# A change to a kernel

A Trainium2 kernel in raw Bass. Each change is traced through the code before it is run; then its result is given, and at the end why.

## The inputs

From the reference program:

~~~python
D_MODEL = 1024
BATCH = 1
SEQ = 512
DEPTH = 2
MLA_HEADS = 8
MLA_Q_LORA = 256
MLA_KV_LORA = 128
MLA_NOPE = 64
MLA_ROPE = 32
MLA_V = 64
MLA_WIDTH = MLA_HEADS * MLA_V
DIFF_HEADS = 4
DIFF_HEAD_DIM = 64
DIFF_WIDTH = DIFF_HEADS * 2 * DIFF_HEAD_DIM
DIFF_ROT = DIFF_HEAD_DIM // 4
ROPE_THETA = 500000.0
Q_BLOCK = 128
DEEPNORM_ALPHA = (2 * DEPTH) ** 0.25
DEEPNORM_BETA = (8 * DEPTH) ** -0.25
LN_EPS = 1e-5
RMS_EPS = 1e-6
IN_SPLITS = (MLA_Q_LORA, MLA_KV_LORA, MLA_ROPE, MLA_WIDTH,
             DIFF_WIDTH, DIFF_WIDTH, DIFF_WIDTH, DIFF_WIDTH, 2 * D_MODEL)
IN_COLS = sum(IN_SPLITS)
SSM_WIDTH = 512
SSM_GROUP = 16
SSM_GROUPS = SSM_WIDTH // SSM_GROUP
SSM_STATE = 64
LOG_DT_MIN = math.log(1e-3)
LOG_DT_MAX = math.log(1e-1)
ATTN_HEADS = 8
HEAD_DIM = 64
ATTN_WIDTH = ATTN_HEADS * HEAD_DIM
D_FF = 2816
FFN_RES = 0.5
N_SUB = 3
IN_WIDTH = SSM_WIDTH + 3 * ATTN_WIDTH + ATTN_HEADS + 2 * D_MODEL
_drawn_inputs = setup_inputs
def setup_inputs(seed=0):
    out = dict(first_inputs(seed))
    for name, value in second_inputs(seed + 1).items():
        if name != "x":
            out[name + "_2"] = value
    return out
def setup_inputs(seed=0):
    import zlib
    import numpy as np
    out = dict(_drawn_inputs(seed))
    spreads = {}
    factors = {'g_q': 8.0,
     'w_q_up': 3.417,
     'g_kv': 8.0,
     'w_kv_up': 3.075,
     'diff_lambda': 2.829,
     'g_diff': 8.0,
     'w_branch_a': 3.06,
     'b_merge': 8.0,
     'mod_b_2': 2.9,
     'norm_pre_2': 4.306,
     'norm_post_2': 5.621,
     'ssm_a_re_2': 200.0,
     'ssm_a_im_2': 65.64,
     'ssm_log_dt_2': 80.832,
     'ssm_b_re_2': 118.52,
     'ssm_b_im_2': 114.736,
     'ssm_c_re_2': 126.632,
     'ssm_c_im_2': 125.856}
    for name, (base, spread) in spreads.items():
        noise = np.random.default_rng([zlib.crc32(name.encode()), seed]).standard_normal(out[name].shape)
        drawn = base * np.exp(spread * noise) if base else spread * noise
        out[name] = __import__('jax').numpy.asarray(drawn.astype(out[name].dtype))
    for name, factor in factors.items():
        out[name] = (out[name] * factor).astype(out[name].dtype)
    return out
~~~

## The kernel

This version passes the check below. Parts that the changes do not touch are left out, as marked.

~~~python
import math
import numpy as np
import concourse.bass as bass
from concourse import mybir
from contextlib import ExitStack
F32 = mybir.dt.float32
F32R = mybir.dt.float32r
ALU = mybir.AluOpType
ACT = mybir.ActivationFunctionType
AX = mybir.AxisListType
P = 128
D = 1024
T = 512
DEPTH = 2
KT = D // P
TT = T // P
HA, QL, KVL, NOPE, ROPE, VH = 8, 256, 128, 64, 32, 64
# ... lines 18 to 26 left out
C_KR = QL + KVL
C_GA = C_KR + ROPE
C_QD = C_GA + AW
C_KD = C_QD + DW
C_VD = C_KD + DW
C_GB = C_VD + DW
C_G = C_GB + DW
RING = 4
BLK = 1024
SW, SG, SN, SP_ = 512, 16, 16, 64
NG = SW // SG
# ... lines 38 to 45 left out
CH = 8
NC = T // CH
# ... lines 48 to 56 left out
def rotary_table(rot, places, offsets):
    half = rot // 2
# ... lines 59 to 68 left out
def constants():
    ca, sa, ra = rotary_table(ROPE, P, [NOPE])
    cd, sd, rd = rotary_table(ROT, P, [0, DH])
    mask = np.where(np.arange(P)[None, :] <= np.arange(P)[:, None], 0.0, -1e30).astype(np.float32)
# ... lines 73 to 79 left out
class Ring:
    def __init__(self, raw, hi, lo):
        self.raw, self.hi, self.lo = raw, hi, lo
    def signals(self, sem):
        own = Ring(self.raw, self.hi, self.lo)
        own.load = [sem(f"w_load{s}") for s in range(RING)]
        own.hi_done, own.lo_done, own.used = sem("w_hi_done"), sem("w_lo_done"), sem("w_used")
# ... lines 87 to 96 left out
def fetch(sp, ring, n, s, src):
# ... lines 98 to 100 left out
    dst = ring.raw[s][:, 0:k * c].rearrange("p (k c) -> p k c", k=k)
# ... lines 102 to 120 left out
def values(nc, pe, ring, b0, xh, xl, out, after=None):
# ... lines 122 to 142 left out
        last = nc.tensor.matmul(out[r, 0:P], weight, x[:, g * P:(g + 1) * P], start=start, stop=stop)
# ... lines 144 to 147 left out
        last = nc.tensor.matmul(out[:, g * P:(g + 1) * P], one_row, r, start=True, stop=True)
# ... lines 149 to 151 left out
        last = nc.tensor.matmul(out[:, t * P:(t + 1) * P], r[:, t:t + 1].broadcast_to([P, P]), ident, start=True, stop=True)
    return last
def first_block(nc, block, mem, consts, own, prev, after, bank, xT, xh, xl, l, w_in, g_q, w_q_up, g_kv, w_kv_up,
                diff_lambda, g_diff, w_branch_a, w_branch_b, b_merge, w_out, ln_gamma, ln_beta,
                lam_dram, c, mod_w, mod_cols, x_dram, tables, big):
    ident, rot_a, rot_d, rope_dram, ones, eps = consts
# ... lines 158 to 177 left out
    SG = mem("SG", [P, 2 * TT, T], F32)
# ... lines 179 to 230 left out
    B_QD, B_KD, B_UP, B_VD, B_GA, B_GB, B_F = 4, 8, 12, 16, 20, 24, 28
# ... lines 232 to 255 left out
    per = {B_VD: 2, B_VD + 1: 2, B_VD + 2: 2, B_VD + 3: 3, B_GA: 3, B_GA + 1: 2, B_GA + 2: 2}
# ... lines 257 to 262 left out
    FIRST_CH, HALF = 16, 8
# ... lines 264 to 268 left out
    before = [max((d for d in range(i) if slot_of[d] is not None and slot_of[d] == slot_of[i]), default=-1) for i in range(NCH)]
    load_at, at = [], 0
    for i in range(NCH):
# ... lines 272 to 274 left out
        first = B_VD + 2 if i < 3 else B_VD + 9 if i < FIRST_CH else B_GB + 8
        at = max(at, first if before[i] < 0 else chunk_at[before[i]] + 9)
# ... lines 277 to 287 left out
    def hold(label, b):
        turn[label] = (b, used[b])
        used[b] += 1
# ... lines 291 to 299 left out
    for label, b in (("sum_lat", 4), ("rkr", 6), ("root_q", 5), ("root_kv", 7)):
# ... lines 301 to 346 left out
    for i, label in enumerate(order):
# ... lines 348 to 354 left out
    for i, label in enumerate(order):
# ... lines 356 to 358 left out
    for label, b in ((("mod", NGR - 5), 4), (("mod", NGR - 4), 5), (("out", 4), 6), (("mod", NGR - 3), 7), (("out", 5), 4),
                     (("mod", NGR - 2), 5), (("out", 6), 6), (("out", 7), 7), (("mod", NGR - 1), 4), ("near", 0), ("mean", 1), ("square", 2),
                     ("rstd", 3), ("moved", 5)):
        hold(label, b)
    own.used, own.end, own.spreads, own.s_spread = used, B_END, 2 + HD, s_spread
# ... lines 364 to 366 left out
    def free(pe, label):
        b, k = turn[label]
        if k:
            pe.wait_ge(evac[b], k)
        elif prev is not None:
            pe.wait_ge(prev.evac[b], prev.used[b])
        return bank[b]
    def held(label):
        return bank[turn[label][0]]
    def read(ins, label):
        return ins.then_inc(evac[turn[label][0]], 1)
    def wait_read(eng, label):
        b, k = turn[label]
        eng.wait_ge(evac[b], k + 1)
# ... lines 381 to 389 left out
    def _(sp):
        def source(n):
            if n < B_UP:
                first = ([0, P, 2 * P, C_KR - NOPE] + [C_QD + m * P for m in range(4)] + [C_KD + m * P for m in range(4)])[n]
# ... lines 394 to 400 left out
            kind, m = filler(n)
            ap, first = {"ga": (w, C_GA), "gb": (w, C_GB), "g1": (w, C_G), "g2": (w, C_G + D),
                         "ba": (wba, 0), "bb": (wbb, 0), "out": (wo, 0)}[kind]
            return ap[:, :, first + m * P:first + (m + 1) * P]
        def modulation(i):
            slot, first = slot_of[i], i // 4 * 512
# ... lines 407 to 421 left out
        def half(h):
# ... lines 423 to 429 left out
        if prev is None:
            sp.dma_start(tables[:, :], big[:, :]).then_inc(s_tab, 16)
            for i in range(4):
                part = slice(i * 256, i * 256 + 256)
# ... lines 434 to 473 left out
    def _(pe):
# ... lines 475 to 506 left out
        nc.tensor.matmul(free(pe, "lam")[:, 0:4 * DH], ones[0:1, 3, :], lp[0:1, :], start=True, stop=True).then_inc(s_vect, 1)
# ... lines 508 to 517 left out
        def swap(i, src, rot, rows=slice(0, P)):
            out = free(pe, ("r", i))
            nc.tensor.matmul(out[rows, :], rot[rows, rows], src, start=True, stop=True).then_inc(s_rotated, 1)
        for s in range(4):
            n = B_QD + s
            product(free(pe, ("qd", s)), n, s, KT, xh, xl).then_inc(ring.used, 1)
            if s == 0:
# ... lines 525 to 527 left out
                token_sums(nc, b[:, 4:8], (sq[:, 2, :],), ones[:, 1, 0:1]).then_inc(s_sums, 1)
# ... lines 529 to 531 left out
            if s == 2:
                pe.wait_ge(s_root, 1)
                for i, label in enumerate(("root_q", "root_kv")):
                    spread(nc, free(pe, label), lat_r[:, 4 * i:4 * i + 4], ident).then_inc(s_spread, 1)
# ... lines 536 to 577 left out
        def fill(n):
            kind, m = filler(n)
# ... lines 580 to 584 left out
            product(free(pe, (kind, m)), n, n % 4, kt, x, x_lo).then_inc(ring.used, 1)
# ... lines 586 to 648 left out
        def sums_d(h):
            out = free(pe, ("sumd", h))
            pe.wait_ge(s_sqd, h + 1)
            token_sums(nc, out, (sqd[:, h, :],), ones[:, 1, 0:1]).then_inc(s_sums, 1)
        def root_d(h):
            out = free(pe, ("rootd", h))
            pe.wait_ge(s_root, 2 + h)
            spread(nc, out, head_r[:, 4 * h:4 * h + 4], ident).then_inc(s_spread, 1)
# ... lines 657 to 702 left out
        def tile_sums(m):
# ... lines 704 to 709 left out
            packed_sums(nc, square, lnq[m % 4][:, :], ones[:, 2, 0:32], m == 0, m == KT - 1).then_inc(
                s_stat if m == KT - 1 else s_lsq, 1)
        for m in range(4, KT):
# ... lines 713 to 715 left out
            for k in range(KT):
                if m == 4 and k == 2:
                    nc.tensor.matmul(free(pe, "near"), ones[:, 1, :], xT[:, 0, :], start=True, stop=True).then_inc(s_stat, 1)
# ... lines 719 to 725 left out
        packed_spread(nc, free(pe, "rstd"), lstd[:, :], ident).then_inc(s_spread, 1)
        pe.wait_ge(s_root, 3 + HD)
        packed_spread(nc, free(pe, "moved"), lmean[:, :], ident).then_inc(s_spread, 1)
    @block.scalar
    def _(act):
# ... lines 731 to 733 left out
        def copy(dst, label, src, scale=1.0):
            read(nc.scalar.activation(dst, src, ACT.Copy, scale=scale), label)
        if prev is None:
            for i in range(KT):
                act.wait_ge(s_xturn, i + 1)
                nc.scalar.activation(xh[:, i, :], held(("in", i)), ACT.Copy).then_inc(s_xhi, 1)
# ... lines 740 to 752 left out
        nc.scalar.activation(lat_r[:, :], held("sum_lat")[:, 0:8], ACT.Sqrt, bias=eps[:, 0:1]).then_inc(s_std, 1)
# ... lines 754 to 756 left out
        for q, dst, b0, scale in (("qd", QD, B_QD, DH ** -0.5), ("kd", KD, B_KD, 1.0)):
# ... lines 758 to 762 left out
        nc.scalar.activation(KTr[NOPE:QK, :, :], krT[NOPE:QK, None, :].broadcast_to([ROPE, HA, T]), ACT.Copy).then_inc(s_krb, 1)
# ... lines 764 to 782 left out
        for s in range(4):
            act.wait_ge(ring.used, B_GA + s + 1)
            nc.scalar.activation(SG[:, s, :], held(("ga", s))[:, :], ACT.Tanh, scale=0.5).then_inc(s_th, 1)
# ... lines 786 to 815 left out
        def root_of(h):
            act.wait_ge(s_sums, 3 + h)
            nc.scalar.activation(head_r[:, 4 * h:4 * h + 4], held(("sumd", h))[:, 0:4], ACT.Sqrt, bias=eps[:, 1:2]).then_inc(s_std, 1)
        def gate(n):
            kind, m = filler(n)
            act.wait_ge(ring.used, n + 1)
            if kind == "gb":
                nc.scalar.activation(SG[:, 4 + m, :], held((kind, m))[:, :], ACT.Tanh, scale=0.5).then_inc(s_th, 1)
# ... lines 824 to 868 left out
        nc.scalar.activation(lstd[:, :], lvar[:, :], ACT.Sqrt, bias=eps[:, 2:3]).then_inc(s_std, 1)
        for m in range(KT):
            act.wait_ge(s_norm, m + 1)
            nc.scalar.activation(xT[:, m, :], xT[:, m, :], ACT.Identity, bias=vcol[:, V_LB + m:V_LB + m + 1]).then_inc(s_final, 1)
            if after is not None:
                act.wait_ge(s_final, m + 1)
                nc.scalar.activation(xh[:, m, :], xT[:, m, :], ACT.Copy).then_inc(s_high, 1)
# ... lines 876 to 878 left out
    def _(dve):
# ... lines 880 to 925 left out
        for i, label in enumerate(("root_q", "root_q", "root_kv")):
# ... lines 927 to 1033 left out
        def taken(n):
            kind, m = filler(n)
# ... lines 1036 to 1058 left out
        for t in range(4):
            wait_read(dve, ("o", t))
            split_dve(nc, dve, step, YAh[:, t, :], YAl[:, t, :], SG[:, t, :]).then_inc(s_ya, 1)
# ... lines 1062 to 1181 left out
    "y_cross", "mean_ready", "root_ready", "root_spread", "tanh", "hidden", "m_in", "gate_out0",
    "gate_out1", "gate_in0", "gate_in1", "y_sum", "dve_step", "tables", "pre_std", "post_ready", "scaled", "new_mean",
    "h_high", "y_added", "out_turned", "out_written")
# ... lines 1185 to 1191 stand in the diff
    def __init__(self, nc, ctx, ring, tag, layer, mixer):
        Signals.__init__(self, nc, ctx, ring, tag)
        self.s = {x: self.sem(x) for x in SECOND_SIGNALS}
        self.s.update(mixer)
        self.since = {x: n * layer for x, n in MIXER_SIGNALS.items()}
        self.bank_used = None
# ... lines 1198 to 1204 stand in the diff
    GP = NG // 2
    V_MB, V_NP, V_NQ, V_FB, NV = 0, 72, 96, 120, 121
    vrow = mem("vrow2", [P, P], F32)
# ... lines 1208 to 1211 left out
    prow = mem("prow", [P, P], F32)
    pcol = mem("pcol", [P, 3, GP], F32)
    ldt = mem("ldt", [P, 2], F32)
# ... lines 1215 to 1237 left out
    mem.at = big
# ... lines 1239 to 1241 left out
    Cr, Ci = mem("Cr", [P, GP, 9, SG], F32), mem("Ci", [P, GP, 9, SG], F32)
    Kn = mem("Kn", [P, CH, P], F32)
    Btr, Bti = mem("Btr", [P, GP, P], F32), mem("Bti", [P, GP, P], F32)
    Mt = mem("Mt", [P, NG, P], F32)
# ... lines 1246 to 1251 left out
        return dict(over="vcol2", skip=64 * i) if i < 8 else dict(over="ones", skip=64 * i)
    small = {x: mem(x, [P, GP], mybir.dt.int32 if x == "ki" else F32, **home(x)) for x in places}
    small.update((x, mem(x, [P, GP], F32)) for x in ("rho", "u_r", "u_i", "v_r", "v_i"))
# ... lines 1255 to 1257 left out
    mem.at = big
    fwide = mem("fwide", [P, KT, P], F32, over="VT")
    fwh, fwl = mem("fwh", [P, KT, P], F32R, over="Kn"), mem("fwl", [P, KT, P], F32R, over="VT", skip=4 * KT * P)
    half = 4 * GP * NC
    T1r, T1i = mem("T1r", [P, GP, P], F32, over="Mt"), mem("T1i", [P, GP, P], F32, over="Mt", skip=4 * GP * P)
    ct = [mem(f"ct{i}", [P, GP, CH, SG], F32, over=x) for i, x in enumerate(("Btr", "Bti"))]
    ccol = mem("ccol", [P, 2, GP, SG], F32, over="Mt")
    crow = mem("crow", [P, 2, 4, 2, SP_], F32, over="Mt", skip=4096)
    z1, z2 = (mem(x, [P, GP, NC // 2], F32, over="Mt", skip=8192 + i * half // 2) for i, x in enumerate(("z1", "z2")))
    tt_ = [mem(f"tt{i}", [P, GP, P], F32, over="Btr", skip=i * 4 * GP * P) for i in range(2)]
    U = mem("U", [P, NG, NC], F32, over="us")
# ... lines 1269 to 1275 stand in the diff
    gtv = gt[:, :, :].rearrange("p t (c s) -> p t s c", s=CH)
    stg = [mem(f"stg{i}", [P, T], F32, over=x) for i, x in enumerate(("Br", "rstd"))]
    gr = [mem(f"gr{i}", [P, T], F32, over="us", skip=4 * T * i) for i in range(4)]
    PTr = [mem(f"PT2{i}", [P, TT, P], F32, over="Btr", skip=half + i * 16 * P) for i in range(2)]
    oh, ol = mem("oh", [P, 4, T], F32R, over="Cr"), mem("ol", [P, 4, T], F32R, over="Ci")
    MH, ML = mem("MH2", [P, KT, T], F32R, over="QT2"), mem("ML2", [P, KT, T], F32R, over="Mt")
# ... lines 1282 to 1286 left out
    def hold(label, b):
        turn[label] = (b, used[b])
        used[b] += 1
# ... lines 1290 to 1300 left out
    for label, b in (("sq0", 7), ("ysq0", 6), ("ycr0", 5), ("post0", 4), ("pre1", 7)):
# ... lines 1302 to 1324 left out
        hold(("g", f), f % 4 if f < NFA - 2 else f - NFA + 8)
    NI = HF * TT
    NS = NI // 2
# ... lines 1328 to 1340 stand in the diff
    for m in range(KT):
        for i, x in enumerate(("zv", "zg", "ab")):
            hold((x, m), 3 * (m % 2) + i)
    for m in range(KT):
        hold(("mo", m), m % 4)
    for label, b in (("sq1", 7), ("ysq1", 6), ("ycr1", 5), ("post1", 4), ("pre2", 7)):
# ... lines 1347 to 1356 left out
        for label, b in (("sq2", 7), ("ysq2", 6), ("ycr2", 5), ("post2", 4), ("pre3", 7)):
            hold(label, b)
    own.bank_used = used
# ... lines 1360 to 1367 left out
    def free(pe, label):
        b, k = turn[label]
        if k:
            pe.wait_ge(evac[b], k)
        elif prev is not None:
            pe.wait_ge(prev.evac[b], prev.bank_used[b])
        return bank[b]
    def held(label):
        return bank[turn[label][0]]
    def read(ins, label):
        return ins.then_inc(evac[turn[label][0]], 1)
    def wait_read(eng, label):
        b, k = turn[label]
        eng.wait_ge(evac[b], k + 1)
# ... lines 1382 to 1400 left out
    fin = [ffn_w_in[bass.ds(l, 1), i].rearrange("a (k p) c -> p (a k) c", p=P) for i in range(2)]
    fout = [ffn_w_out[bass.ds(l, 1), i].rearrange("a (k p) c -> p (a k) c", p=P) for i in range(2)]
    def rows(ap, layer):
        if len(ap.shape) == 3:
            return ap[bass.ds(layer, 1)].rearrange("a i (k c) -> (a i k) c", c=P)
        return ap[bass.ds(layer, 1)].rearrange("a (k c) -> (a k) c", c=P)
    @block.sync
    def _(sp):
        def parameters():
            sp.dma_start(prow[0:GP, :], a_re[bass.ds(l, 1)].rearrange("a (g h) p -> (a g) (h p)", h=2)).then_inc(s["params_in"], 16)
            sp.dma_start(prow[GP:2 * GP, :], a_im[bass.ds(l, 1)].rearrange("a (g h) p -> (a g) (h p)", h=2)).then_inc(s["params_in"], 16)
            sp.dma_start(ldt[2 * GP:3 * GP, :], log_dt[bass.ds(l, 1)].rearrange("a (g h) -> (a g) h", h=2)).then_inc(s["params_in"], 16)
            for dst, ap in ((Br, b_re), (Bi, b_im)):
                sp.dma_start(dst[:, :, :], ap[bass.ds(l, 1)].rearrange("a (g h) p n -> (h p) (a g) n", h=2)).then_inc(s["params_in"], 16)
            with nc.allow_non_contiguous_dma(reason="eight columns and eight numbers"):
                sp.dma_start(fw[:, :, :], mix[:, :, M_F:M_F + HF]).then_inc(s["params_in"], 16)
            for a in range(4):
                own = ssm_d[bass.ds(l, 1)].rearrange("a (q j h m) -> a q j h m", q=2, j=CH, h=2)[:, a % 2, :, a // 2, :]
                sp.dma_start(dmat[32 * a:32 * a + SG, :, :], own.broadcast_to([SG, CH, SG])).then_inc(s["params_in"], 16)
        def ffn(sub):
            def hidden(i):
                for b in range(4):
                    col = i * (2 * P) + (b // 2 * P + b % 2 * FF)
                    cols = bass.ds(col, P) if not isinstance(i, int) else slice(col, col + P)
# ... lines 1425 to 1458 left out
        for i, ap in enumerate((c_re, c_im)):
            for d in range(2):
                sp.dma_start(crow[:, i, :, d, :], ap[bass.ds(l, 1)].rearrange("a (t g) m p -> (g m) (a t) p", t=4)).then_inc(s["c_rows"], 16)
# ... lines 1462 to 1465 left out
        sp.dma_start(u_dram.rearrange("(t p) c -> p t c", p=P), us[:, :, :, :].rearrange("p t s c -> p t (s c)")).then_inc(s["u_out"], 16)
        for b in range(4):
            fetch(sp, ring, B_V + b, b, mix[:, 2 * b:2 * b + 2, M_V:M_V + SW])
        sp.wait_ge(s["u_out"], since["u_out"] + 16)
        uv = u_dram.rearrange("(g n) (s c) -> n s g c", n=SG, s=CH)
        for t in range(CH):
            sp.dma_start(U[t * SG:(t + 1) * SG, :, :], uv[:, t, :, :]).then_inc(s["u_in"], 16)
        def taps(*steps):
            for t in steps:
                for a in range(4):
                    to = Mt[t * SG:(t + 1) * SG, :, 0:(CH - t) * SG].rearrange("p (q j h) c -> p q j h c", q=2, h=2)[:, a % 2, :, a // 2, :]
                    sp.dma_start(to, Kn[32 * a:32 * a + SG, :, t * SG:P]).then_inc(s["m_in"], 16)
        for f in range(10):
            gate(f)
        sp.wait_ge(s["m_cleared"], since["m_cleared"] + 1)
        sp.wait_ge(s["skip_added"], since["skip_added"] + 4)
        for i in range(4):
            taps(2 * i, 2 * i + 1)
            gate(10 + i)
        for f in (14, 15):
# ... lines 1486 to 1497 stand in the diff
            sp.wait_ge(*kept(f))
        for m in range(2, KT):
# ... lines 1500 to 1506 left out
            for v in range(2):
                sp.dma_start(gr[m % 2 * 2 + v][:, :], g_dram[2 * (KT - 1 - m) + v]).then_inc(s[f"gate_in{m % 2}"], 16)
# ... lines 1509 to 1521 left out
    def _(pool):
# ... lines 1523 to 1534 left out
        nc.gpsimd.memset(Mt[:, :, :].rearrange("p g c -> p (g c)"), 0.0).then_inc(s["m_cleared"], 1)
# ... lines 1536 to 1539 left out
    def _(pe):
# ... lines 1541 to 1543 left out
        def product(out, n, b, kt, x, x_lo, wait=None, off=0, k0=0, total=None, at=0):
            wh, wl = weights(n, b)
            total = total or kt
            for k in range(kt):
                if wait is not None:
                    pe.wait_ge(wait, at + k0 + k + 1)
# ... lines 1550 to 1553 left out
        def products(labels, n0, x, x_lo, at, banks=None):
            banks = banks or [free(pe, label) for label in labels]
            order = [(k, b) for k in range(KT - 2) for b in range(4)] + [(k, b) for b in range(4) for k in (KT - 2, KT - 1)]
            for k, b in order:
                if b == 0:
                    pe.wait_ge(s["h_split"], at + k + 1)
# ... lines 1560 to 1598 left out
        def turn_vectors(label, to):
            pe.wait_ge(to["vectors_in"], 64)
            nc.tensor.transpose(free(pe, label)[:, 0:NV], vrow[0:NV, :], ident[0:NV, 0:NV]).then_inc(to["vectors_turned"], 1)
        if prev is None:
            turn_vectors("vec", s)
        def ffn(sub):
# ... lines 1605 to 1619 left out
            for m in range(KT):
                pe.wait_ge(evac[m % 2], m // 2 + turn[f"out{sub}"][m % 2])
                for b in range(4):
                    n = 4 * m + (B_OF[sub] + b)
                    if sub == m == 0 and b == 2:
                        pe.wait_ge(s["dt_spread"], since["dt_spread"] + 1)
                        out = free(pe, "prow")
                        nc.tensor.transpose(out[:, 0:3 * GP], prow[0:3 * GP, :], ident[0:3 * GP, 0:3 * GP]).then_inc(s["vectors_turned"], 1)
# ... lines 1628 to 1636 left out
        for i, label in enumerate(("crow_r", "crow_i")):
# ... lines 1638 to 1644 left out
        pe.wait_ge(s["f_split"], since["f_split"] + 1)
# ... lines 1646 to 1664 left out
        for i in range(2):
            out = free(pe, ("kt", i))
            for j in range(4 * i, 4 * i + 4):
                o = out[:, j % 4 * P:(j % 4 + 1) * P]
                for a in (0, 2, 1, 3):
                    gp, h = a % 2 * 8 + j, a // 2
                    r, to = slice(h * SP_, h * SP_ + SP_), slice(32 * a, 32 * a + 32)
# ... lines 1672 to 1676 left out
        for i in range(8):
            src = (T1r, T1i)[i // 4]
# ... lines 1679 to 1688 left out
        for part, label in ((Btr, "xr"), (Bti, "xi")):
            for i in range(2):
                out = free(pe, (label, i))
                for g8 in range(8):
                    gp = 8 * i + g8
                    for h in range(2):
                        r = slice(h * SP_, (h + 1) * SP_)
                        last = nc.tensor.matmul(out[r, g8 * NC:(g8 + 1) * NC], part[:, gp, r], U[:, 2 * gp + h, :], start=True, stop=True)
                last.then_inc(s["injected"], 1)
        for f in range(3, NFA - 1):
            gate(f)
        pe.wait_ge(s["cum_ready"], since["cum_ready"] + 1)
        for t in range(4):
            wait_read(pe, ("q", t))
# ... lines 1703 to 1715 left out
                nc.tensor.matmul(out[side][:, q * P:n], ident_r[:, :], mask_r[:, :], start=False, stop=True).then_inc(s["scores"], 1)
        def y_product(i):
            if i == 0:
# ... lines 1719 to 1732 stand in the diff
            out = free(pe, ("t", j))
            for k in range(q + 1):
                last = nc.tensor.transpose(out[:, k * P:(k + 1) * P], PX[j % 4][:, k * P:(k + 1) * P], ident[:, :])
# ... lines 1736 to 1748 left out
                        ins.then_inc(s["attended"], 1)
        scores(0)
        scores(1)
# ... lines 1752 to 1764 stand in the diff
            n = B_MG + 2 * m
            if m == 0:
                pe.wait_ge(s["z_split"], since["z_split"] + 4)
# ... lines 1768 to 1772 left out
        for m in range(KT):
            product(free(pe, ("mo", m)), B_MO + m, m % 4, KT, MH, ML, wait=s["merged"] if m == 0 else None, at=since["merged"]).then_inc(ring.used, 1)
        exit_norm(1)
        ffn(1)
        if after is None:
            for k in range(KT):
                pe.wait_ge(s["y_sum"], 8 * 2 + k + 1)
                to = free(pe, ("out", k))
# ... lines 1781 to 1784 left out
    def _(act):
# ... lines 1786 to 1797 left out
        def sqrt_table():
            nc.scalar.activation(warm[:, :], eps[:, 0:1], ACT.Sqrt).then_inc(s["tables"], 1)
        def take_y(i, m, src):
# ... lines 1801 to 1805 left out
            nc.scalar.activation(y[:, m, :], src, ACT.Identity, scale=post_s[:, i, m:m + 1]).then_inc(s["y_scaled"], 1)
            if i < EXITS:
                nc.scalar.activation((tot["ysq"] if into else ysq[m % 2])[:, :], src, ACT.Square, scale=post_s[:, i, m:m + 1]).then_inc(s["y_square"], 1)
# ... lines 1809 to 1811 left out
        def exit_norm(i):
            act.wait_ge(s["mean_ready"], i + 2 - E0)
            root(post_r, f"sq{i}")
            if i < EXITS:
                act.wait_ge(s["new_mean"], i + 1)
                nc.scalar.activation(pre_r, ms[:, :], ACT.Sqrt, bias=eps[:, 0:1]).then_inc(s["pre_std"], 1)
        def shift(i, k):
            to, at = stage(i)
            if k < KT - 1:
                act.wait_ge(to["scaled"], 7 * at + k + 1)
            else:
                wait_read(act, f"pre{i}")
            nc.scalar.activation(xh[:, k, :], th[k % 2][:, :], ACT.Identity, bias=modc[:, at, 0, k:k + 1]).then_inc(to["h_high"], 1)
# ... lines 1825 to 1827 left out
        def fetch_vectors(layer, to):
            for a, ap in ((V_MB, rows(mod_b, layer)), (V_NP, rows(norm_pre, layer)), (V_NQ, rows(norm_post, layer))):
                act.dma_start(vrow[a:a + ap.shape[0], :], ap).then_inc(to["vectors_in"], 16)
            act.dma_start(vrow[V_FB:V_FB + 1, :].rearrange("a (x h) -> a x h", h=HF),
                          forget_b[bass.ds(layer, 1)][:, None, :].broadcast_to([1, P // HF, HF])).then_inc(to["vectors_in"], 16)
# ... lines 1833 to 1885 left out
        for t in range(4):
            act.wait_ge(ring.used, B_U + t + 1)
            read(nc.scalar.activation(us[:, t, :, :], held(("u", t)).rearrange("p (c s) -> p s c", s=CH), ACT.Copy), ("u", t))
            hi(B_U + 4 + t)
        for q, dst, b0, scale in (("k", KTr, B_K, 1.0), ("q", QT, B_Q, 64 ** -0.5)):
            for t in range(4):
                act.wait_ge(ring.used, b0 + t + 1)
                read(nc.scalar.activation(dst[:, t, :], held((q, t)), ACT.Copy, scale=scale), (q, t))
                hi(b0 + 4 + t)
        act.wait_ge(s["f_logits"], since["f_logits"] + 1)
        act.wait_ge(s["params_in"], since["params_in"] + 16 * 10)
        nc.scalar.activation(fl[1][:, :], held("f")[:, :], ACT.Identity, bias=fb[:, :]).then_inc(s["f_biased"], 1)
        read(nc.scalar.activation(fl[0][:, :], held("f")[:, :], ACT.Abs, bias=fb[:, :]), "f")
        wait_read(act, "f")
        nc.scalar.activation(fl[0][:, :], fl[0][:, :], ACT.Exp, scale=-1.0).then_inc(s["f_exp"], 1)
        act.wait_ge(s["f_exp"], since["f_exp"] + 1)
        nc.scalar.activation(fl[0][:, :], fl[0][:, :], ACT.Ln, bias=ones[:, 3, 0:1]).then_inc(s["f_log"], 1)
# ... lines 1903 to 1909 left out
        def gate(f):
# ... lines 1911 to 1916 left out
            dst = buffer(f) if f < 12 else gr[(f // 2 + 1) % 2 * 2 + f % 2]
            read(nc.scalar.activation(dst[:, :], held(("g", f)), ACT.Tanh, scale=0.5), ("g", f))
            hi(B_G + 4 + f)
            if f < 12:
                wait_read(act, ("g", f))
                act.dma_start(g_dram[f], dst[:, :]).then_inc(kept(f)[0], 16)
# ... lines 1923 to 1928 left out
        for i in range(8):
            act.wait_ge(s["b_turned"], since["b_turned"] + i + 1)
            dst = (Btr, Bti)[i // 4]
            read(nc.scalar.activation(dst[:, i % 4 * 4:i % 4 * 4 + 4, :].rearrange("p g c -> p (g c)"), held(("bt", i)), ACT.Copy), ("bt", i))
        for f in range(2, NFA - 1):
# ... lines 1934 to 1944 stand in the diff
                nc.scalar.activation(gt[:, t - 1, :], gt[:, t - 1, :], ACT.Tanh, scale=math.sqrt(2 / math.pi)).then_inc(s["gelu_tanh"], 1)
        def exps(j):
            n = (place(j)[1] + 1) * P
# ... lines 1948 to 1952 left out
        def keep_pair(p):
            act.wait_ge(s["attended"], since["attended"] + 2 * p + 2)
            nc.scalar.activation(oh[:, p, :], held(("o", p)), ACT.Copy).then_inc(s["o_high"], 1)
# ... lines 1956 to 1959 left out
        for j in range(NI):
# ... lines 1961 to 1964 left out
            read(nc.scalar.activation(PTr[side][:, 0:q + 1, :],
                                      held(("t", j))[:, 0:(q + 1) * P].rearrange("p (k t) -> p k t", t=P), ACT.Copy), ("t", j))
            if side:
                g = j // 2
                for i in (2 * g + 4, 2 * g + 5):
                    if i < NI:
# ... lines 1971 to 1976 stand in the diff
            gelu(j)
        keep_pair(HF // 2 - 1)
# ... lines 1979 to 2004 left out
    def _(dve):
# ... lines 2006 to 2022 left out
        def take_vectors(layer, label, to, post):
            dve.wait_ge(to["vectors_turned"], 1)
# ... lines 2025 to 2028 left out
            V.tensor_tensor(flat[:, None, :], mod_cols[:, bass.ds(layer, 1), :], vcol[:, None, 0:MODC // P], ADD).then_inc(to["modulation"], 1)
            dve.wait_ge(to["modulation"], 1)
# ... lines 2031 to 2033 left out
            V.tensor_scalar(post[:, 2, :], post[:, 2, :], 0.5, None, MUL).then_inc(to["post_ready"], 1)
        if prev is None:
            take_vectors(l, "vec", s, post_s)
        def cross(i, m):
            dve.wait_ge(s["y_scaled"], 8 * i + m + 1)
            to = tot["ycr"] if m == 0 else ycr[m % 2]
            V.tensor_tensor(to[:, :], y[:, m, :], xT[:, m, :], MUL).then_inc(s["y_cross"], 1)
# ... lines 2041 to 2050 left out
        def entry_norm():
# ... lines 2052 to 2055 left out
            at = {}
# ... lines 2057 to 2067 left out
        def low(i, k):
            to, at = stage(i)
            dve.wait_ge(to["h_high"], 8 * at + k + 1)
            V.scalar_tensor_tensor(xl[:, k, :], th[k % 2][:, :], modc[:, at, 0, k:k + 1], xh[:, k, :].bitcast(F32), ADD, SUB).then_inc(to["h_split"], 1)
        def exit_norm(i):
# ... lines 2073 to 2088 left out
            at = {}
            def part(k):
# ... lines 2091 to 2096 left out
            def added(k):
                if k == KT - 1:
                    wait_read(dve, label)
                else:
                    dve.wait_ge(step.sem, at[k])
                V.tensor_tensor(xT[:, k, :], xT[:, k, :], y[:, k, :], ADD).then_inc(s["y_sum"], 1)
            def scaled(k):
                to, to_i = stage(i + 1)
                dve.wait_ge(s["y_sum"], 8 * i + k + 1)
                if k >= 2:
                    dve.wait_ge(to["h_split"], 8 * to_i + k - 1)
                ins = V.scalar_tensor_tensor(th[k % 2][:, :], xT[:, k, :], pre_s[:, to_i, k:k + 1], held(nxt), MUL, MUL)
                ins.then_inc(to["scaled"] if k < KT - 1 else evac[turn[nxt][0]], 1)
# ... lines 2110 to 2126 left out
            to, to_i = stage(i + 1)
            dve.wait_ge(to["h_split"], 8 * to_i + KT)
# ... lines 2129 to 2134 left out
        def prepare(m):
            if m == 0:
                dve.wait_ge(s["vectors_turned"], 2)
                read(V.tensor_copy(pcol[:, :, :].rearrange("p i g -> p (i g)"), held("prow")[:, 0:3 * GP]), "prow")
                wait_read(dve, "prow")
# ... lines 2140 to 2200 left out
        def ffn(sub):
            part = 2 * sub
# ... lines 2203 to 2206 left out
            def hidden(i):
                step.n = i * 2 + base
                for v in range(2):
# ... lines 2210 to 2216 left out
                    to = bass.ds(i * 2 + v, 1)
                    ts(HH[:, to, :], t[:, None, :], 0.5, MUL)
                    V.scalar_tensor_tensor(HL[:, to, :], t[:, None, :], 0.5, HH[:, to, :].bitcast(F32), MUL, SUB).then_inc(s["hidden"], 1)
            with nc.vector.Fori(0, FT // 2) as i:
                hidden(i)
            step.n = base + FT
            if sub == 0:
                dve.wait_ge(s["params_in"], since["params_in"] + 16 * 10)
                V.tensor_copy(prow[2 * GP:3 * GP, :].rearrange("g (h p) -> g h p", h=2),
                              ldt[2 * GP:3 * GP, :, None].broadcast_to([GP, 2, SP_])).then_inc(s["dt_spread"], 1)
                for a in range(4):
                    q = slice(32 * a, 32 * a + SG)
                    step.mark(V.tensor_tensor(dmat[q, :, :], dmat[q, :, :], ident[q, None, q].broadcast_to([SG, CH, SG]), MUL))
                for a in range(4):
                    ts(pick[32 * a:32 * a + 32, :], ident[32 * a:32 * a + 32, 32 * a:32 * a + HF], -1.0, MUL)
                step.done(dve, V.tensor_copy(ident_r[:, :], ident))
# ... lines 2233 to 2248 left out
        split_dve(nc, dve, step, fwh[:, :, :], fwl[:, :, :], fwide[:, :, :]).then_inc(s["f_split"], 1)
# ... lines 2250 to 2258 left out
        while k < NC:
# ... lines 2260 to 2262 left out
            if k < NC:
                cmul(f[c2], f[d2], f[a], f[b], f[a], f[b], f["w1"], f["w2"])
                a, b, c2, d2 = c2, d2, a, b
        for i, label in enumerate(("crow_r", "crow_i")):
            dve.wait_ge(s["c_turned"], since["c_turned"] + i + 1)
            for h in range(2):
                r = slice(h * SP_, (h + 1) * SP_)
                src = held(label)[r, :].rearrange("p (q h m) -> p q h m", h=2, m=SG)[:, :, h, :]
                ins = V.tensor_copy(ccol[r, i, :, :], src)
                if h:
                    read(ins, label)
                    wait_read(dve, label)
                else:
                    step.done(dve, ins)
        full = [P, GP, CH, SG]
# ... lines 2278 to 2284 left out
        V.tensor_tensor(Cr[:, :, 0:CH, :], ta, tb, SUB).then_inc(s["c_powers"], 1)
# ... lines 2286 to 2313 left out
        V.tensor_copy(mask_r[:, :], mask).then_inc(s["cum_ready"], 1)
        for i in range(2):
            wait_read(dve, ("kt", i))
        for a in range(4):
            own = Kn[32 * a:32 * a + SG, :, P - SG:P]
            V.tensor_tensor(own, own, dmat[32 * a:32 * a + SG, :, :], ADD).then_inc(s["skip_added"], 1)
# ... lines 2320 to 2340 left out
        for i in range(2):
# ... lines 2342 to 2346 left out
            V.tensor_tensor(Xr[:, g, :], t1, t2, SUB).then_inc(s["states"], 1)
# ... lines 2348 to 2352 left out
        def gelu(j):
            t, what = divmod(j - 21, 2)
            if what == 0 and 0 <= t < 4:
                dve.wait_ge(s["gelu_square"], since["gelu_square"] + t + 1)
                ts(gt[:, t, :], gt[:, t, :], 0.044715, MUL, 1.0, ADD)
                V.tensor_tensor(gtv[:, t, :, :], gtv[:, t, :, :], ych[:, t, :, :], MUL).then_inc(s["gelu_arg"], 1)
            t -= 1
            if what == 0 and 0 <= t < 4:
                dve.wait_ge(s["gelu_tanh"], since["gelu_tanh"] + t + 1)
                stt(gtv[:, t, :, :], gtv[:, t, :, :], 1.0, ych[:, t, :, :], ADD, MUL)
                ts(zh[:, t, :], gt[:, t, :], 0.5, MUL)
                V.scalar_tensor_tensor(zl[:, t, :], gt[:, t, :], 0.5, zh[:, t, :].bitcast(F32), MUL, SUB).then_inc(s["z_split"], 1)
# ... lines 2365 to 2415 left out
class Memory:
    LINE = 256
    def __init__(self, nc, base, end):
        self.nc, self.at, self.end, self.place, self.tag, self.phase = nc, base, end, {}, "", 0
    def align(self):
        self.at += (self.phase - self.at) % self.LINE
    def __call__(self, name, shape, dtype, over=None, skip=0):
# ... lines 2423 to 2426 left out
        if over is None:
            at = self.at
            self.at += size
            assert self.at <= self.end, (name, self.at - self.end)
        else:
            at = self.place[over] + skip
        self.place[name] = at
        return self.nc.alloc_sbuf_tensor_at(name + self.tag, shape, dtype, offset=at)
def program(nc, out, arg):
    big_np, rope_np, lam_np = constants()
    rope_dram = nc.inline_tensor(rope_np, name="rotary")
# ... lines 2438 to 2440 left out
    with ctx:
        base = (nc.sbuf_base + 31) // 32 * 32
        size = (nc.sbuf_usable_end - base) // 32 * 32 - 64
        ctx.enter_context(nc.sbuf_tensor("arena", [P, size // 4], F32))
        mem = Memory(nc, base, base + size)
        bank = [ctx.enter_context(nc.psum_tensor(f"bank{b}", [P, T], F32))[:, :] for b in range(8)]
        tables = mem("tables_sb", [P, big_np.shape[1]], F32)
        ident, rot_a, rot_d, mask = (tables[:, i * P:(i + 1) * P] for i in range(4))
        ones = mem("ones", [P, 4, P], F32)
        mem.phase = mem.at % mem.LINE
        ring = Ring(*([mem(f"w_{kind}{s}", [P, BLK], dtype) for s in range(RING)]
                      for kind, dtype in (("raw", F32), ("hi", F32R), ("lo", F32R))))
        xT = mem("xT", [P, KT, T], F32)
        xh = mem("xh", [P, KT, T], F32R)
# ... lines 2455 to 2461 stand in the diff
        own = [Signals(nc, first_ctx, ring, f"_l{l}") for l in range(DEPTH)]
        block = work.enter_context(nc.Block())
        for l in range(DEPTH):
            mem.at, mem.tag = start, f"_l{l}"
            first_block(nc, block, mem, (ident, rot_a, rot_d, rope_dram, ones, eps), own[l], own[l - 1] if l else None,
# ... lines 2467 to 2469 left out
        mem.tag = ""
        numbers = [x.num for signals in own for x in signals.sems]
# ... lines 2472 to 2475 left out
        mem.at = start
        carried = (mem("fb", [P, 1], F32), mem("modc", [P, NSUB, 3, KT], F32), mem("pre_s", [P, NSUB, KT], F32),
                   mem("ms", [P, P], F32, over="tables_sb", skip=4 * P), [mem(f"post_s{i}", [P, NSUB, KT], F32) for i in range(DEPTH)])
        behind = mem.at
        second_ctx, work = ExitStack(), ExitStack()
        mixer = {x: second_ctx.enter_context(nc.semaphore(x)) for x in MIXER_SIGNALS}
        own = [SecondSignals(nc, second_ctx, ring, f"_s{l}", l, mixer) for l in range(DEPTH)]
# ... lines 2483 to 2489 stand in the diff
FIRST = ["w_in", "g_q", "w_q_up", "g_kv", "w_kv_up", "diff_lambda", "g_diff", "w_branch_a", "w_branch_b",
         "b_merge", "w_out", "ln_gamma", "ln_beta"]
SECOND = [x + "_2" for x in ("mod_b", "norm_pre", "norm_post", "ffn_w_in", "ffn_w_out", "mix_w_in",
                             "forget_b", "ssm_a_re", "ssm_a_im", "ssm_log_dt", "ssm_b_re", "ssm_b_im", "ssm_c_re",
                             "ssm_c_im", "ssm_d", "glu_w", "attn_w_out", "mix_w_out")]
# ... lines 2495 to 2509 left out
~~~

## The check

Each version is built for the chip and then run in the instruction-level simulator with its race detector on. The run must end, and the outputs must be finite and agree with the reference within bounds. A version can fail by a data race, a semaphore race, a deadlock, NaN or inf, wrong values, a read of memory that it has not written, or a refusal by the build. The simulator fills memory that was never written with NaN and refuses most reads of bytes that still belong to an earlier tile.

## Change 1, to the kernel above

~~~diff
--- before.py
+++ after.py
@@ -1185,7 +1185,7 @@
 MIXER_SIGNALS = dict(
     params_in=160, dt_spread=1, tanh_r=1, tanh_x=1, sines=2, r_ready=1, x_ready=1, angle_ready=1, c_rows=64,
     c_turned=2, b_powers=2, b_turned=8, c_powers=2, k_taps=2, m_cleared=1, u_out=16, u_in=128, injected=4, states=4,
-    chunk_out=4, y_out=128, y_in=16, gelu_square=4, gelu_arg=4, gelu_tanh=4, skip_added=4, z_split=4, f_split=1,
+    chunk_out=4, y_turned=4, gelu_square=4, gelu_arg=4, gelu_tanh=4, skip_added=4, z_split=4, f_split=1,
     f_logits=1, f_biased=1, f_exp=1, f_log=1, cum_ready=1, scores=HF * TT, maxima=HF * TT, probs=HF * TT,
     turned=HF * TT, attended=HF, o_high=HF // 2, merged=KT)
 class SecondSignals(Signals):
@@ -1198,7 +1198,7 @@
 def second_block(nc, block, mem, consts, own, prev, after, carried, out, bank, xT, xh, xl, l, mod_b, norm_pre,
                  norm_post, ffn_w_in, ffn_w_out, mix_w_in, forget_b, a_re, a_im, log_dt, b_re, b_im,
                  c_re, c_im, ssm_d, glu_w, attn_w_out, mix_w_out, mod_cols):
-    ident, mask, ones, eps, u_dram, y_dram, g_dram = consts
+    ident, mask, ones, eps, u_dram, g_dram = consts
     ring, evac, s, since = own.ring, own.evac, own.s, own.since
     EXITS = 2 if after is None else NSUB
     E0 = 0 if prev is None else 1
@@ -1269,7 +1269,7 @@
     Er, Ei = (mem(x, [P, GP, NC], F32, over="th0", skip=i * half) for i, x in enumerate(("Er", "Ei")))
     sa, sb = (mem(x, [P, GP // 2, NC], F32, over="Btr", skip=half + i * half // 2) for i, x in enumerate(("sa", "sb")))
     Zr, Zi, Xr = (mem(x, [P, GP, NC], F32, over="Btr", skip=i * half) for i, x in ((0, "Zr"), (2, "Zi"), (3, "Xr")))
-    Yc = mem("Yc", [P, NG, NC], F32, over="Kn")
+    Yt = mem("Yt", [P, CH, NG // 2, SG], F32, over="Kn")
     gt = mem("gt", [P, 4, T], F32, over="Kn")
     ych = mem("ych", [P, 4, CH, NC], F32, over="Bti")
     zh, zl = mem("zh", [P, 4, T], F32R, over="Bti"), mem("zl", [P, 4, T], F32R, over="Kn")
@@ -1328,13 +1328,15 @@
     YS = 2
     for f in range(NFA, NF):
         hold(("g", f), 7)
-    for j in range(2 * YS + 8):
+    for j in range(2 * YS + 16):
         hold(("t", j), 4)
     for i in range(4):
         hold(("y", i), 5)
+    for i in range(4):
+        hold(("yt", i), 5)
     for j in range(NI):
         hold(("s", j), j % 4)
-        if j >= 2 * YS + 8:
+        if j >= 2 * YS + 16:
             hold(("t", j), 4 + j % 2)
     for p in range(HF // 2):
         hold(("o", p), 6)
@@ -1486,12 +1488,6 @@
             gate(f)
         for i in range(3):
             merge_block(i)
-        wait_read(sp, ("y", 3))
-        yv = y_dram.rearrange("(g m) (t c) -> m t g c", m=SG, t=CH)
-        for t in range(CH):
-            sp.dma_start(yv[:, CH - 1 - t, :, :], Yc[t * SG:(t + 1) * SG, :, :]).then_inc(s["y_out"], 16)
-        sp.wait_ge(s["y_out"], since["y_out"] + 16 * 8)
-        sp.dma_start(ych[:, :, :, :].rearrange("p t s c -> p t (s c)"), y_dram.rearrange("(t p) c -> p t c", p=P)).then_inc(s["y_in"], 16)
         for i in range(3, 10):
             merge_block(i)
         for f in (10, 11):
@@ -1719,14 +1715,27 @@
                 pe.wait_ge(s["m_in"], 16 * 32)
                 pe.wait_ge(s["states"], since["states"] + 4)
             out = free(pe, ("y", i))
-            for g8 in range(8):
-                g = 16 * (i // 2) + 2 * g8 + i % 2
-                r = slice(g % 2 * SP_, g % 2 * SP_ + SP_)
-                o = out[:, g8 * NC:(g8 + 1) * NC]
-                nc.tensor.matmul(o, Mt[:, g, :], U[:, g, :], start=True, stop=False)
-                nc.tensor.matmul(o, Cr[r, g // 2, 0:8, :].rearrange("p j m -> p (j m)"), Xr[r, g // 2, :], start=False, stop=False)
-                last = nc.tensor.matmul(o, Ci[r, g // 2, 0:8, :].rearrange("p j m -> p (j m)"), Zi[r, g // 2, :], start=False, stop=True)
+            for g4 in range(4):
+                o = [out[half * NC:(half + 1) * NC, g4 * P:(g4 + 1) * P] for half in range(2)]
+                at = [16 * half + 4 * i + g4 for half in range(2)]
+                for half, g in enumerate(at):
+                    nc.tensor.matmul(o[half], U[:, g, :], Mt[:, g, :], start=True, stop=False)
+                for x, to in ((Xr, Cr), (Zi, Ci)):
+                    for half, g in enumerate(at):
+                        r = slice(g % 2 * SP_, g % 2 * SP_ + SP_)
+                        last = nc.tensor.matmul(o[half], x[r, g // 2, :], to[r, g // 2, 0:8, :].rearrange("p j m -> p (j m)"),
+                                                start=False, stop=x is Zi)
             last.then_inc(s["chunk_out"], 1)
+        def turn_y(i):
+            out = free(pe, ("yt", i))
+            half, first = i // 2, i % 2 * 8
+            r = slice(half * NC, (half + 1) * NC)
+            wait_read(pe, ("y", 3))
+            for j in range(CH):
+                t = CH - 1 - j
+                last = nc.tensor.transpose(out[:, t * NC:(t + 1) * NC],
+                                           Yt[r, j, first:first + 8, :].rearrange("p g m -> p (g m)"), ident[r, r])
+            last.then_inc(s["y_turned"], 1)
         def turn_probs(j):
             q = place(j)[1]
             pe.wait_ge(s["probs"], since["probs"] + j + 1)
@@ -1752,13 +1761,15 @@
         gate(NFA - 1)
         for g in range(NS):
             turn_probs(2 * g)
-            if g < YS + 4:
+            if g < YS + 8:
                 scores(g + 2)
             turn_probs(2 * g + 1)
-            if YS + 4 <= g < NS - 2:
+            if YS + 8 <= g < NS - 2:
                 scores(g + 2)
             if YS <= g < YS + 4:
                 y_product(g - YS)
+            if YS + 4 <= g < YS + 8:
+                turn_y(g - YS - 4)
             gate_parts(g)
             attend(g)
         for m in range(KT):
@@ -1934,11 +1945,15 @@
             gate(f)
         def take_chunk(i):
             act.wait_ge(s["chunk_out"], since["chunk_out"] + i + 1)
-            read(nc.scalar.activation(Yc[:, 16 * (i // 2):16 * (i // 2) + 16, :].rearrange("p (g h) c -> p h g c", h=2)[:, i % 2], held(("y", i)).rearrange("p (g c) -> p g c", g=8), ACT.Copy), ("y", i))
+            read(nc.scalar.activation(Yt[:, :, 4 * i:4 * i + 4, :].rearrange("p j g m -> p g j m"),
+                                      held(("y", i)).rearrange("p (g j m) -> p g j m", g=4, j=CH), ACT.Copy), ("y", i))
+        def keep_y(i):
+            act.wait_ge(s["y_turned"], since["y_turned"] + i + 1)
+            read(nc.scalar.activation(ych[:, i, :, :], held(("yt", i)).rearrange("p (s c) -> p s c", s=CH), ACT.Copy), ("yt", i))
         def gelu(j):
             t, what = divmod(j - 20, 2)
             if what == 0 and 0 <= t < 4:
-                act.wait_ge(s["y_in"], since["y_in"] + 16)
+                wait_read(act, ("yt", 3))
                 nc.scalar.activation(gtv[:, t, :, :], ych[:, t, :, :], ACT.Square).then_inc(s["gelu_square"], 1)
             if what == 0 and 0 <= t - 1 < 4:
                 act.wait_ge(s["gelu_arg"], since["gelu_arg"] + t)
@@ -1971,6 +1986,8 @@
                         exps(i)
                 if YS <= g < YS + 4:
                     take_chunk(g - YS)
+                if YS + 4 <= g < YS + 8:
+                    keep_y(g - YS - 4)
                 f, ks = parts[g]
                 if KT - 1 in ks:
                     gate(f)
@@ -2455,7 +2472,7 @@
         xl = mem("xl", [P, KT, T], F32R)
         mod_cols = mem("mod_cols", [P, DEPTH, MODC // P], F32)
         eps = mem("eps", [P, 4], F32)
-        u_dram, y_dram = (nc.dram_tensor(x, (SW, T), F32, kind="Internal").ap() for x in ("u_scratch", "y_scratch"))
+        u_dram = nc.dram_tensor("u_scratch", (SW, T), F32, kind="Internal").ap()
         g_dram = nc.dram_tensor("g_scratch", (12, P, T), F32, kind="Internal").ap()
         start = mem.at
         first_ctx, work = ExitStack(), ExitStack()
@@ -2483,7 +2500,7 @@
         block = work.enter_context(nc.Block())
         for l in range(DEPTH):
             mem.at, mem.tag = behind, f"_s{l}"
-            second_block(nc, block, mem, (ident, mask, ones, eps, u_dram, y_dram, g_dram), own[l], own[l - 1] if l else None,
+            second_block(nc, block, mem, (ident, mask, ones, eps, u_dram, g_dram), own[l], own[l - 1] if l else None,
                          own[l + 1] if l + 1 < DEPTH else None, carried, out, bank, xT, xh, xl, l, *(arg[x] for x in SECOND), mod_cols)
         work.close()
         second_ctx.close()
~~~

### Trace

**Step 1, the hunks.**
- `MIXER_SIGNALS` drops `y_out`, `y_in` and adds `y_turned=4`.
- `consts` loses `y_dram`, at the unpacking, at the DRAM declaration and at the call.
- `Yc` [P,32,64] becomes `Yt` [P,8,16,16], both over `Kn`.
- Holds: `("t", j)` stays on bank 4 up to j=19 (was 11), and four `("yt", i)` join bank 5.
- SP loses the store to `y_dram`, its waits and the reload of `ych`.
- PE `y_product` swaps operands, and `turn_y` is new. The loop moves its bounds to `YS + 8` and calls `turn_y` at g=6..9.
- ACT: `take_chunk` writes `Yt`, `keep_y` is new, and `gelu` waits on `("yt", 3)`.

**Step 2, values of the swapped product.** NC = 512/8 = 64, NG = 32, GP = 16. The old output was `Mt[:, g, :]`.T @ `U[:, g, :]`, rows (j m), columns c. The new one is its transpose: stationary `U[:, g, :]` [128,64], moving `Mt[:, g, :]` [128,128], output [64,128]. `Xr`/`Cr` and `Zi`/`Ci` are swapped likewise, with K=64 rows `r` on both operands. The slice `0:8, :` is 128 contiguous floats. For i=0, g4=0 the groups are 0 and 16; for i=1, g4=2 they are 6 and 22; for i=3, g4=3 they are 15 and 31. All 32 groups occur once. The shapes agree.

**Step 3, do the start flags clear a live sum?** Half 0 writes partitions 0-63 and half 1 writes 64-127, both at columns g4*128. The Trainium skill's page on PSUM says `first_mm` clears the bank only on the quadrants written. Half 1's start therefore leaves half 0's bits alone. The next start on half 0 comes at g4+1, after both `Zi` matmuls of g4, when nothing more accumulates there. Clearing bits keeps data, so columns 0-127 survive. Both halves have the same parity of g, hence the same row tile. Between g4=0 (rows 0-63) and g4=1 (rows 64-127), two full-height `Mt` matmuls are issued, and the skill's TensorE page has matmuls start and complete in program order. No sum is lost.

**Step 4, the layout into `Yt`.** `take_chunk(i)` reads a bank as g=4, j=8, m=16 and writes `Yt[:, :, 4i:4i+4, :]` viewed p g j m. Both have three free dims, 512 elements. Partition half*64+c then holds y for group 16*half+4i+g4. Range i=0 fills g' 0..3, i=3 fills 12..15. Write and product index agree.

**Step 5, the turn.** `turn_y(0)`: half 0, groups 0..7, input `Yt[0:64, j, 0:8, :]` [64,128], output [128,64] at column (7-j)*64, identity `ident[0:64, 0:64]`. `turn_y(1)` takes groups 8..15. `turn_y(3)`: half 1, `Yt[64:128, j, 8:16, :]`, groups 24..31, identity block `[64:128, 64:128]`, on the same partitions as the input. Channels of i are 128i + g8*16 + m. The old path stored channel (g m), time block CH-1-t, and reloaded `(t p)`; this gives the same `ych[p, i, s, c]`. Eight transposes fill 512 columns, FP32 to FP32. The reversal j to t is preserved.

**Step 6, bank 5 counts.** Holds on bank 5 run y0..y3, yt0..yt3, then t21, t23, and so on. PE uses y0..y3 at g=2..5, yt0..yt3 at g=6..9, and t21 at g=10. Every read is by ACT in that order: `take_chunk` at g=2..5, `keep_y` at g=6..9, then t21. Bank 4 carries t0..t19 and then even j, used in j order. The bounds match: g=9 handles t18, t19, both on bank 4; g=10 has t20 and t21 on banks 4 and 5. `free` and `wait_read` use these indices.

**Step 7, can the loop lock?** At PE g=6, `turn_probs(13)` needs ACT's read of t12; ACT gets there after `turned` for j=12, which needs nothing later from PE. `scores(8)` is issued before it and frees score banks whose readers, `exps(12)` and `exps(13)`, were called in ACT's g=4. This is the pattern of g<6 stretched to g<10. `turn_y(0)` needs y3 read, done by ACT at g=5. ACT's `keep_y(0)` needs `y_turned` 1, given at PE g=6 before `gate_parts`. `turn_y(1)` at g=7 needs yt0 read in ACT g=6. At g=10, t21 needs yt3 read, which ACT does at g=9. `gelu(20)` waits for yt3, already behind in its own queue. No cycle appears; omitted loop lines are not judged.

**Step 8, aliasing of `Yt`.** `Kn` is 4 KiB, so `Yt` (8 KiB) covers `Kn` and `Btr`+0..4096, exactly `Yc`'s bytes. `PTr` starts at `Btr`+`half` = +4096, just past it. `gt` covers `Yt`; its first write is `gelu(20)`, after `wait_read(act, ("yt", 3))`, which follows `y_turned` 4, which follows the last transpose. `zl` comes later still. `Yt` now lives until g=9, and `gt` first appears at g=10.

**Step 9, aliasing of `ych`.** `ych` is over `Bti`, where `Zi` (`Btr`+8192) and `Xr` (+12288) lie. `keep_y(0)` overwrites part of `Zi` at g=6. Their last readers are `y_product(3)` at g=5, earlier on PE, and `keep_y(0)` waits for `y_turned`. DVE reads `ych` only after `gelu_square`, which ACT raises after its wait on yt3.

**Step 10, changed read order against `oh`, `ol`, `gr`.** Does the new group order read overwritten bytes? `oh[:, p]` takes `Cr` bytes 2048p..; a gp is 576 bytes. Pair 0 touches gp 0..3, read by i=0 and 1 at g=2,3. `keep_pair(0)` waits for two heads, i.e. four loop trips, so it follows `attend(3)`, which PE issues after `y_product(1)`. Pair 1 (gp 3..7) needs four heads, g=7; `y_product(3)` is at g=5. `ol` over `Ci` has the same geometry; its writing lines are left out. `gr[2]` and `gr[3]` lie on groups 16-31 of `U`. The last read stays at g=5, and group 16-23 reads now end no later than before. Groups 0-15 are read until g=5 instead of g=3. Their users are gates 14 and 15 (`gr[0]`, `gr[1]`), which come after gates 12 and 13; `parts` is left out, but the latter already had to come after g=5.

**Step 11, the removed SP waits.** The wait on y3 also delayed later SP loads. `merge_block(3..9)` goes through the four-slot ring, so its later blocks need merge products consumed, after the loop; those also hold back the `gr` loads. The lines pacing each `gr` load are left out. No printed line still names `y_in`, `y_out`, `Yc` or `y_dram`. `y_turned` rises four times a layer, matching `since`.

**Step 12, weighing.** No printed fault remains. The riskiest new access is `gt` over `Yt`, closed by `wait_read(act, ("yt", 3))`; next is `oh` over `Cr` under the new order, closed by `keep_pair`'s wait on `attended`. Residual risk sits in the left-out lines for gates and pairs. The forecast is a pass.

Verdict before the run: it passes the check (chance of passing: 87 in 100).

### Result

The version failed with a data race.

~~~text
PsumBankConflict: PSUM bank conflict (core 0): PE WRITE(bank5) and the earlier PE WRITE(bank5) both use PSUM bank 5, partitions 0-31, and nothing orders them: the earlier instruction is PE instruction #6661 and engine PE is only synchronized with PE instructions through #6647. PSUM collision: two Tensor Engine matmuls from different row tiles (stationary operands at SBUF partitions 0 and 64, tiling mode 64x64) write the same PSUM bank quadrant (partitions 0-63 and 0-63) without ordering. The PE array runs different row tiles of one tiling mode concurrently; on trn2 this is NRT error 1004 (PSUM_COLLISION) at 4 or more fp32 columns per matmul and silently wrong sums at 1-2 columns.
Prior Instruction I-13240 :  PE Matmult out=[dt.float32@bank5_set:[[512, 64], [1, 128]]] in=[dt.float32@Ci_s0_10756_set:[[2304, 64], [1, 128]], dt.float32@Zi_s0_10816_set:[[1024, 64], [1, 64]]] start_tensor_calc=False stop_tensor_calc=True tile_size=(64, 64) tile_position=(0, 0) 
Current Instruction I-13244 :  PE Matmult out=[dt.float32@bank5_set+128:[[512, 64], [1, 128]]] in=[dt.float32@Cr_s0_10755_set+147456:[[2304, 64], [1, 128]], dt.float32@Xr_s0_10817_set+65536:[[1024, 64], [1, 64]]] start_tensor_calc=False stop_tensor_calc=False tile_size=(64, 64) tile_position=(64, 0) 
~~~

## Trying a fix

The earlier write, I-13240, is `y_product(0)`'s `Zi`/`Ci` product for group 0: SBUF rows 0-63, bank 5, columns 0-127. The current write, I-13244, is group 1's `Xr`/`Cr` product: rows 64-127, columns from 128, the same PSUM partitions 0-63. `at = [16 * half + 4 * i + g4 ...]` alternates parity with `g4`, so two row tiles share a bank quadrant unordered. Step 3 relied on the intervening `Mt` products and queue order, which the race detector does not take as ordering these two row tiles. The old loop kept one parity per `i`. One repair restores that: groups `16 * half + 8 * (i // 2) + 2 * g4 + i % 2`, stored by `take_chunk` in matching places. Between chunks `free` already waits for ACT. `turn_y` uses one half per bank use, so it needs no mending.

~~~diff
--- before.py
+++ after.py
@@ -1718,5 +1718,5 @@
             for g4 in range(4):
                 o = [out[half * NC:(half + 1) * NC, g4 * P:(g4 + 1) * P] for half in range(2)]
-                at = [16 * half + 4 * i + g4 for half in range(2)]
+                at = [16 * half + 8 * (i // 2) + 2 * g4 + i % 2 for half in range(2)]
                 for half, g in enumerate(at):
                     nc.tensor.matmul(o[half], U[:, g, :], Mt[:, g, :], start=True, stop=False)
@@ -1946,5 +1946,5 @@
         def take_chunk(i):
             act.wait_ge(s["chunk_out"], since["chunk_out"] + i + 1)
-            read(nc.scalar.activation(Yt[:, :, 4 * i:4 * i + 4, :].rearrange("p j g m -> p g j m"),
+            read(nc.scalar.activation(Yt[:, :, 8 * (i // 2):8 * (i // 2) + 8, :].rearrange("p j (g h) m -> p h g j m", h=2)[:, i % 2],
                                       held(("y", i)).rearrange("p (g j m) -> p g j m", g=4, j=CH), ACT.Copy), ("y", i))
         def keep_y(i):
~~~

Each chunk now uses one row tile for all its K=64 products, and bank 5 changes row tile only after ACT has read it. Chunks 0 and 1 still cover groups 0-7 and 16-23 together, so the `oh` and `ol` lifetimes stay as traced by g=3 and g=5. The strided `Yt` view keeps three free dimensions and 512 elements. Remaining risk is a fault hidden until now, in the left-out gate pacing around `gr` or in the removed SP waits. Chance of passing: 84 in 100.

The patched version passed the check.

The run confirms that keeping one parity of `g` per filling of bank 5, with `take_chunk` storing by the same rule, clears the reported conflict and keeps the outputs within bounds; it was not run on a chip. The patch cures the fault: it adds no wait and keeps the swapped operands and the on-chip turn. It gives up only the contiguous slice of `Yt` written by each chunk. The run did not test the two hunks apart.

## Why change 1 failed

The deciding rule is in the message and on the Trainium skill's PSUM page: different row tiles of one tiling mode must not write one bank and quadrant unsynchronised.

In the passing kernel `g` was `16 * (i // 2) + 2 * g8 + i % 2`, so `i` alone fixed the row tile, and `free(pe, ("y", i))` put ACT's read of the last filling before the next one.

The message states an error on trn2. Whether the full-height `Mt` matmuls between the named pair would keep the tiles apart on a chip is left open.

The trace in hindsight. Step 3 went wrong. It saw the fault's exact pattern, "Between g4=0 (rows 0-63) and g4=1 (rows 64-127), two full-height `Mt` matmuls are issued", and dismissed it on the ground that matmuls start and complete in program order. It took that order as enough to keep two row tiles apart in PSUM. The TensorE page also describes tiled matmuls that overlap in time despite in-order completion. Setting `r` for g4=0 and g4=1 beside `out[0:64]` would have shown the clash, with no `wait_ge` inside the `g4` loop. Step 3's point about `first_mm` and the bits holds, but "No sum is lost" does not follow from it.

The bank holds of step 6 and the sizes in steps 8 and 9 stand. Step 12's "No printed fault remains" was false, since the clash stands in the printed `y_product`. It named `gt` over `Yt` as the riskiest access, when the new grouping in `y_product` was: the operand swap alone, with one parity per chunk, passed.

To carry over. When a change regroups the matmuls that fill a bank, swaps their operands or moves outputs to other partitions, tabulate for each bank and quadrant which row tiles write it. Two different row tiles of one tiling mode that write one bank and quadrant need a wait or an explicit drain between them; queue order on PE is neither.
